# A change to a kernel

A Trainium2 kernel in Tile for eight cores. Each change is traced through the code before it is run; then its result is given, and at the end why.

## The inputs

From the reference program:

~~~python
D_MODEL = 2048
BATCH = 1
SEQ = 256
DEPTH = 1
RET_HEADS = 8
RET_DK = 128
RET_DV = 256
RET_CHUNK = 128
ROPE_BASE = 10000.0
SWA_Q_HEADS = 16
SWA_KV_HEADS = 4
SWA_HEAD_DIM = 64
SWA_WINDOW = 128
SWA_BLOCK = 128
D_FF = 5632
CONV_WIDTH = 3
RMS_EPS = 1e-6
RET_QK_W = RET_HEADS * RET_DK
RET_V_W = RET_HEADS * RET_DV
SWA_Q_W = SWA_Q_HEADS * SWA_HEAD_DIM
SWA_KV_W = SWA_KV_HEADS * SWA_HEAD_DIM
IN_WIDTHS = (RET_QK_W, RET_QK_W, RET_V_W, RET_V_W, SWA_Q_W, SWA_KV_W, SWA_KV_W, D_MODEL, D_MODEL)
IN_WIDTH = sum(IN_WIDTHS)
IN_SPLITS = tuple(int(s) for s in np.cumsum(IN_WIDTHS)[:-1])
kernel_name = "hybrid_retention_swa_sink_convffn"
_drawn_inputs = setup_float32
def setup_float32(seed: int = 0) -> dict:
    key = jax.random.key(0)
    ks = jax.random.split(key, 16)
    f = jnp.float32
    L = DEPTH
    def nrm(k, shape, scale):
        return jax.random.normal(k, shape, f) * scale
    return {
        "x": jax.random.normal(ks[0], (BATCH, SEQ, D_MODEL), f),
        "g_pre_mix": 1.0 + nrm(ks[1], (L, D_MODEL), 0.02),
        "w_in": nrm(ks[2], (L, D_MODEL, IN_WIDTH), D_MODEL ** -0.5),
        "w_ret_o": nrm(ks[3], (L, RET_V_W, D_MODEL), RET_V_W ** -0.5),
        "w_swa_o": nrm(ks[4], (L, SWA_Q_W, D_MODEL), SWA_Q_W ** -0.5),
        "w_out": nrm(ks[5], (L, D_MODEL, D_MODEL), D_MODEL ** -0.5),
        "swa_sinks": nrm(ks[6], (L, SWA_Q_HEADS), 0.5),
        "g_post_mix": 1.0 + nrm(ks[7], (L, D_MODEL), 0.02),
        "g_pre_ffn": 1.0 + nrm(ks[8], (L, D_MODEL), 0.02),
        "w_up": nrm(ks[9], (L, D_MODEL, 2 * D_FF), D_MODEL ** -0.5),
        "conv_w": nrm(ks[10], (L, CONV_WIDTH, 2 * D_FF), CONV_WIDTH ** -0.5),
        "conv_b": nrm(ks[11], (L, 2 * D_FF), 0.01),
        "w_down": nrm(ks[12], (L, D_FF, D_MODEL), D_FF ** -0.5),
        "g_post_ffn": 1.0 + nrm(ks[13], (L, D_MODEL), 0.02),
    }
def setup_float32(seed=0):
    import zlib
    import numpy as np
    out = dict(_drawn_inputs(seed))
    spreads = {}
    factors = {'swa_sinks': 5.094,
     'g_post_mix': 3.433,
     'g_pre_ffn': 3.452,
     'conv_b': 6.883,
     'g_post_ffn': 4.806}
    for name, (base, spread) in spreads.items():
        noise = np.random.default_rng([zlib.crc32(name.encode()), seed]).standard_normal(out[name].shape)
        drawn = base * np.exp(spread * noise) if base else spread * noise
        out[name] = __import__('jax').numpy.asarray(drawn.astype(out[name].dtype))
    for name, factor in factors.items():
        out[name] = (out[name] * factor).astype(out[name].dtype)
    return out
def setup_inputs():
    return {k: jnp.asarray(v).astype(jnp.bfloat16) for k, v in setup_float32(0).items()}
~~~

## The kernel

This version passes the check below.

~~~python
import ml_dtypes
import numpy as np
import concourse.bass as bass
from concourse import mybir
from concourse.replica_groups import get_hbm_peer
BF = mybir.dt.bfloat16
F32 = mybir.dt.float32
ACT = mybir.ActivationFunctionType
OP = mybir.AluOpType
AX = mybir.AxisListType
RG = [list(range(8))]
EPS = 1e-6
KT = 16
WAXES = ("core_a", "core_b", "hbm")
def input_shard_spec():
    return {
        "w_ret_o": (None, None, WAXES),
        "w_swa_o": (None, None, WAXES),
        "w_out": (None, WAXES, None),
        "w_down": (None, WAXES, None),
    }
def _tables():
    d = 128
    inv = 1.0 / (10000.0 ** (np.arange(0, d, 2, dtype=np.float64) / d))
    ang = np.arange(256, dtype=np.float64)[:, None] * inv[None, :]
    cos, sin = np.cos(ang).T, np.sin(ang).T
    trig = np.stack([cos, sin], axis=1).astype(np.float32)
    gam = 1.0 - 2.0 ** (-5.0 - np.arange(8, dtype=np.float64))
    k = np.arange(128)[:, None]
    q = np.arange(256)[None, :]
    rel = q - k
    dec = np.where(rel[None] >= 0, gam[:, None, None] ** np.maximum(rel, 0)[None], 0.0) * (128.0 ** -0.5)
    qi = np.arange(128)[:, None]
    kj = np.arange(128)[None, :]
    msk = np.zeros((128, 2, 128), np.float32)
    msk[:, 0] = np.where(kj > qi, 0.0, -1e30)
    msk[:, 1] = np.where(kj <= qi, 0.0, -1e30)
    ident = np.eye(128, dtype=np.float32)
    p = np.arange(128)
    blk = (p[:, None] // 8 == p[None, :] // 8).astype(np.float32) / 2048.0
    return trig.reshape(64, 512), dec.astype(np.float32), msk.reshape(128, 256), ident, blk
def kernel(tc, ins, outs):
    with (
        tc.sbuf_pool(name="wp", bufs=1) as wp,
        tc.sbuf_pool(name="sb", bufs=1) as sb,
        tc.sbuf_pool(name="tp", bufs=3) as tp,
        tc.psum_pool(name="ps", bufs=4) as pm,
        tc.psum_pool(name="pb", bufs=4) as pb,
    ):
        with tc.manual_schedule():
            _body(tc, ins, outs, wp, sb, tp, pm, pb)
def _body(tc, ins, outs, wp, sb, tp, pm, pb):
    nc = tc.nc
    x = ins["x"][0]
    w_in, w_up = ins["w_in"][0], ins["w_up"][0]
    w_ret_o, w_swa_o, w_out, w_down = (ins[n][0] for n in ("w_ret_o", "w_swa_o", "w_out", "w_down"))
    out = outs[0][0]
    V, S, T, G = nc.vector, nc.scalar, nc.tensor, nc.gpsimd
    trig_n, dec_n, msk_n, ident_n, blk_n = _tables()
    d_trig = nc.inline_tensor(trig_n, name="c_trig")
    d_dec = nc.inline_tensor(dec_n, name="c_dec")
    d_cst = nc.inline_tensor(np.concatenate([ident_n, blk_n], axis=1).astype(ml_dtypes.bfloat16), name="c_cst")
    d_msk = nc.inline_tensor(msk_n.astype(ml_dtypes.bfloat16), name="c_msk")
    def mm_ps(shape, dtype=F32):
        return pm.tile(shape, dtype, name="mm", tag="mm")
    def sbt(name, shape, dtype=BF, tag=None):
        return sb.tile(shape, dtype, name=name, tag=tag or name)
    def f256(name, shape=(128, 256)):
        return tp.tile(list(shape), F32, name=name, tag="f256", bufs=10)
    def b256(name):
        return tp.tile([128, 256], BF, name=name, tag="b256", bufs=5)
    xs = [sbt(f"x{h}", [128, 2048], tag=f"row{h}") for h in range(2)]
    cst = sbt("cst", [128, 256])
    grow = sbt("grow", [16, 128])
    msk = sbt("msk", [128, 256])
    trig = sbt("trig", [128, 2, 256], F32)
    idb = cst[:, 0:128]
    nc.sync.dma_start(out=xs[0][:], in_=x[0:128, :])
    nc.sync.dma_start(out=xs[1][:], in_=x[128:256, :])
    nc.scalar.dma_start(out=cst[:], in_=d_cst[:, :])
    nc.scalar.dma_start(out=grow[:], in_=ins["g_pre_mix"][0].rearrange("(k p) -> k p", p=128))
    nc.scalar.dma_start(out=trig[0:64], in_=d_trig[:, :].rearrange("p (t n) -> p t n", t=2))
    nc.scalar.dma_start(out=msk[:], in_=d_msk[:, :])
    ones = sbt("ones", [128, 128], F32)
    nhalf = sbt("nhalf", [128, 1], F32)
    sq0, sq1 = sbt("sq0", [128, 256]), sbt("sq1", [128, 256])
    V.memset(ones[:], 1.0)
    V.memset(nhalf[:], -0.5)
    V.memset(sq0[:], 0.0)
    V.memset(sq1[:], 0.0)
    e1 = [sbt(f"e1_{h}", [128, 8, 384]) for h in range(2)]
    r1 = [sbt(f"r1_{h}", [128, 8, 256]) for h in range(2)]
    h2 = [sbt(f"h2_{h}", [128, 8, 256]) for h in range(2)]
    r2 = [t[:, :, 0:256] for t in e1]
    yo = r1
    pidg = nc.gpsimd.partition_id()
    dec = sbt("dec", [128, 256], F32)
    snk = sbt("snk", [128, 2])
    pid = nc.sync.partition_id()
    odd, odd_v, odd_s = pid % 2, nc.vector.partition_id() % 2, nc.scalar.partition_id() % 2
    chain = []
    def ld(out, in_, depth=2, after=()):
        d = nc.sync.dma_start(out=out, in_=in_)
        deps = [chain[-depth]] if depth and len(chain) >= depth else []
        for a in (*deps, *after):
            tc.add_manual_dep(d.ins, a.ins.name,
                              mybir.DependencyInfo(mybir.DependencyClass.Sync, mybir.DependencyReason.DATA),
                              reason="load order")
        chain.append(d)
        return d
    def half_off(s, odd, unit):
        return odd * unit if s == 0 else unit - odd * unit
    def cols(base, width, idx, s):
        return w_in[bass.ds(half_off(s, odd, 1024), 1024), bass.ds(idx * width + base, width)].rearrange(
            "(k p) c -> p k c", p=128)
    wa0 = wp.tile([128, 8, 1024], BF, name="wa0", tag="wa0")
    wa1 = wp.tile([128, KT, 512], BF, name="wa1", tag="wa1")
    wa2 = wp.tile([128, KT, 512], BF, name="wa2", tag="wa2")
    wa3 = wp.tile([128, KT, 256], BF, name="wa3", tag="wa3")
    w_ro = wp.tile([128, 16, 256], BF, name="w_ro")
    w_so = wp.tile([128, 8, 256], BF, name="w_so")
    w_o = wp.tile([128, 2, 2048], BF, name="w_o")
    kvh = pid // 2
    w_sq, w_kv, w_k, w_q = wa0[:, :, 0:256], wa0[:, :, 256:384], wa0[:, :, 384:640], wa0[:, :, 640:896]
    w_vs, w_g, w_gr, w_gs = wa1[:, :, 0:256], wa2[:, :, 0:256], wa2[:, :, 256:512], wa3[:]
    ld(w_sq, cols(6144, 256, kvh, 0), 0)
    ld(wa0[:, :, 256:320], cols(7168, 64, kvh, 0), 0)
    ld(wa0[:, :, 320:384], cols(7424, 64, kvh, 0), 0)
    ld(w_k, cols(1024, 256, kvh, 0), 3)
    ld(w_q, cols(0, 256, kvh, 0), 3)
    for base, w in ((2048, w_vs), (4096, w_g), (7680, w_gr), (9728, w_gs)):
        for s in range(2):
            ld(w[:, s * 8:s * 8 + 8, :], cols(base, 256, pid, s), 3)
    sd = nc.sync.dma_start
    crow = sbt("crow", [44, 128])
    consts, crows = [], []
    def bcast_rows(name):
        t = sbt(name, [128, 256])
        g = ins[name][0].rearrange("(g c) -> g c", c=256)
        consts.append(lambda: sd(out=t[:], in_=g.partition_broadcast(16)))
        return t
    gpost, gpre = (bcast_rows(n) for n in ("g_post_mix", "g_pre_ffn"))
    xr = [sbt(f"xr{h}", [128, 256]) for h in range(2)]
    for h in range(2):
        consts.append(lambda h=h: sd(out=xr[h][:], in_=x[bass.ds(pid * 16 + h * 128, 16), :].rearrange(
            "a (g c) -> a g c", g=8)))
    gpost2 = bcast_rows("g_post_ffn")
    for src, nj, o in ((ins["conv_w"][0], 3, 0), (ins["conv_b"], 1, 33)):
        for s in range(2):
            r0 = o + s * 5 * nj
            crows.append(lambda src=src, nj=nj, s=s, r0=r0: nc.gpsimd.dma_start(
                out=crow[r0:r0 + 5 * nj, :],
                in_=src[:, bass.ds(pidg * 704 + 5632 * s, 640)].rearrange("j (b p) -> j b p", p=128)))
            r1_ = o + 10 * nj
            crows.append(lambda src=src, nj=nj, s=s, r0=r1_: nc.gpsimd.dma_start(
                out=crow[r0:r0 + nj, s * 64:s * 64 + 64], in_=src[:, bass.ds(pidg * 704 + 5632 * s + 640, 64)]))
    def some_consts(n):
        for _ in range(min(n, len(consts))):
            consts.pop(0)()
    for k0 in (0, 8):
        ld(w_ro[:, k0:k0 + 8, :], w_ret_o[k0 * 128:(k0 + 8) * 128, :].rearrange("(k p) c -> p k c", p=128))
    ld(w_so[:], w_swa_o.rearrange("(k p) c -> p k c", p=128))
    for kb in range(2):
        ld(w_o[:, kb, :], w_out[kb * 128:(kb + 1) * 128, :])
    w_u, w_d = [None] * 3, [None] * 3
    def ffn_loads():
        for i in range(3):
            c0 = (0, 256, 448)[i]
            t = w_u[i] = wp.tile([128, KT, 512], BF, name=f"w_u{i}", tag=f"wa{(0, 2, 1)[i]}")
            for k0 in (0, 8):
                for s in range(2):
                    yield lambda **kw: ld(
                        t[:, k0:k0 + 8, s * 256:s * 256 + 256],
                        w_up[k0 * 128:(k0 + 8) * 128, bass.ds(pid * 704 + (5632 * s + c0), 256)].rearrange(
                            "(k p) c -> p k c", p=128), **kw)
        for i in range(3):
            t = w_d[i] = wp.tile([128, 2, 2048], BF, name=f"w_d{i}", tag="wa3" if i == 2 else f"w_d{i}")
            if i == 2:
                G.memset(t[64:128, 1, :], 0.0)
            for j in range(2):
                kp = 64 if i == 2 and j == 1 else 128
                r0 = (2 * i + j) * 128
                yield lambda **kw: ld(t[0:kp, j, :], w_down[r0:r0 + kp, :], **kw)
    ffn_ld = ffn_loads()
    def load_more(n, after=()):
        for i in range(n):
            f = next(ffn_ld, None)
            if f is not None:
                f(after=after if i == 0 else ())
    hT = sbt("hT", [128, KT, 256])
    rbc = sbt("rbc", [128, 256], F32)
    trg = sbt("trg", [128, 2, 256], F32)
    gcol = sbt("gcol", [128, 16], F32)
    idf, blk = sbt("idf", [128, 128], F32), sbt("blk", [128, 128], F32)
    rstd, rstdh, ssx = (sbt(n, [128, 2], F32) for n in ("rstd", "rstdh", "ssx"))
    snkf = sbt("snkf", [128, 2], F32)
    snd = [sbt(f"snd{h}", [128, 384]) for h in range(2)]
    s0, s1 = sbt("s0", [128, 256]), sbt("s1", [128, 128])
    vv = [sbt(f"vv{h}", [128, 256]) for h in range(2)]
    sv = [sbt(f"sv{h}", [128, 2, 64]) for h in range(2)]
    skT = sbt("skT", [128, 256])
    thg = [sbt(f"thg{n}", [128, 2, 2, 128], F32) for n in range(2)]
    def exch(cc, i, dst, src, **kw):
        inc = cc.remote_dma_broadcast_einops(dst, src, remote_sem=cc.sems[i], **kw)
        cc.wait_inc(cc.sems[i], inc, acquire=[dst])
    def allgather(cc, i, dst, src):
        exch(cc, i, dst[:], src[:], repeat="R p f -> S p R f")
    def scatter(cc, sems, dst, src, h):
        exch(cc, sems[h], dst[:, :, h * 128:(h + 1) * 128],
             src[:, h * 1024:(h + 1) * 1024].rearrange("p (g c) -> p g c", g=8), rearrange="R (S a) g c -> S (a g) R c")
    def half_cols(w, nb):
        h, q = nb // 2, nb % 2
        return w.rearrange("p (g h c) -> p h g c", h=2, c=128)[:, h, 4 * q:4 * q + 4, :]
    fillers = []
    def fill(n):
        while n > 0 and fillers:
            try:
                n -= next(fillers[0])
            except StopIteration:
                fillers.pop(0)
    def drain(g):
        for _ in g:
            pass
        if g in fillers:
            fillers.remove(g)
    prcv = sbt("prcv", [128, 4, 256])
    def half_proj(psnd, w, i):
        p = pb.tile([128, 2, 256], F32, name="hp", tag="big")
        for b in range(2):
            for k in range(8):
                T.matmul(p[:, b, :], w[:, k, b * 128:(b + 1) * 128], hT[:, k, :], start=(k == 0), stop=(k == 7))
        S.copy(psnd[:, i:i + 1, :], p[:, bass.ds(1 - odd_s, 1), :])
        return p
    def own_sum(p, i):
        t = f256("ps")
        V.tensor_tensor(t[:].unsqueeze(1), p[:, bass.ds(odd_v, 1), :], prcv[:, i:i + 1, :], OP.add)
        return t
    def pair_send(cc, psnd, i, lo, hi):
        for arm in tc.SwitchCoreId([mybir.EngineType.Pool], n=128):
            peer = get_hbm_peer(arm.pa)
            cc.remote_dma(prcv[:, lo:hi, :], psnd[:, lo:hi, :], remote_sem=cc.sems[i], pid=peer.peer_pid,
                          routing_id=peer.peer_routing_id, dma_engine_mask=peer.peer_dma_mask)
        cc.wait_inc(cc.sems[i], 16, acquire=[prcv[:, lo:hi, :]])
    def gates(n, s):
        w = (w_gr, w_gs)[s]
        p = pb.tile([128, 2, 128], F32, name="gp", tag="big")
        for b in range(2):
            for k in range(KT):
                T.matmul(p[:, b, :], w[:, k, b * 128:(b + 1) * 128], hT[:, k, n * 128:(n + 1) * 128],
                         start=(k == 0), stop=(k == KT - 1))
                if (b, k) != (1, KT - 1):
                    yield 1
        gt = f256("gt", (128, 2, 128))
        V.tensor_tensor(gt[:], p[:], rbc[:, n * 128:(n + 1) * 128].unsqueeze(1).to_broadcast([128, 2, 128]), OP.mult)
        S.activation(thg[n][:, s], gt[:], ACT.Tanh, scale=0.5)
        yield 1
    def rope_a(p):
        a, b = f256("rope_a"), f256("rope_b")
        V.tensor_tensor(a[:], p[:], trg[:, 0, :], OP.mult)
        V.tensor_tensor(b[0:64, :], p[64:128, :], trg[64:128, 1, :], OP.mult)
        V.tensor_tensor(b[64:128, :], p[0:64, :], trg[0:64, 1, :], OP.mult)
        return a, b
    def rope(p, name):
        a, b = rope_a(p)
        q = sbt(name, [128, 256])
        V.tensor_tensor(q[:], a[:], b[:], OP.add)
        return q
    sw = {}
    def swa_scores(n):
        nk = 128 * (n + 1)
        p = mm_ps([128, 2, 256])
        for j, sq in enumerate((sq0, sq1)):
            T.matmul(p[:, j, 0:nk], sq[:, n * 128:(n + 1) * 128], skT[:, 0:nk], start=True, stop=True)
        mk = msk[:, 256 - nk:256].unsqueeze(1).to_broadcast([128, 2, nk])
        sc = tp.tile([128, 2, 256], F32, name="sc", tag="sm", bufs=4)
        V.scalar_tensor_tensor(sc[:, :, 0:nk], p[:, :, 0:nk], 0.125, mk, OP.mult, OP.add)
        sw[n] = dict(nk=nk, sc=sc)
    def swa_max(n):
        s = sw[n]
        nk, sc = s["nk"], s["sc"]
        m, d, nm = (tp.tile([128, 2], F32, name=i) for i in ("m", "d", "nm"))
        V.tensor_reduce(m[:], sc[:, :, 0:nk], AX.X, OP.max)
        V.tensor_tensor(m[:], m[:], snkf[:], OP.max)
        V.tensor_scalar(nm[:], m[:], -1.0, None, OP.mult)
        V.tensor_tensor(d[:], snkf[:], m[:], OP.subtract)
        e = tp.tile([128, 2, 256], F32, name="e", tag="sm", bufs=4)
        sm, es = (tp.tile([128, 2], F32, name=i) for i in ("smx", "es"))
        for j in range(2):
            S.activation(e[:, j, 0:nk], sc[:, j, 0:nk], ACT.Exp, bias=nm[:, j:j + 1], accum_out=sm[:, j:j + 1])
        S.activation(es[:], d[:], ACT.Exp)
        s.update(e=e, sm=sm, es=es)
    def swa_norm(n):
        s = sw[n]
        nk, e, sm, es = s["nk"], s["e"], s["sm"], s["es"]
        V.tensor_tensor(sm[:], sm[:], es[:], OP.add)
        V.reciprocal(sm[:], sm[:])
        pp = tp.tile([128, 2, 256], BF, name="pp", tag="smb", bufs=4)
        for j in range(2):
            V.tensor_scalar(pp[:, j, 0:nk], e[:, j, 0:nk], sm[:, j:j + 1], None, OP.mult)
        s["pp"] = pp
    def swa_trans(n):
        pp = sw[n]["pp"]
        pt = mm_ps([128, 2, 2, 128], BF)
        for j in range(2):
            for c in range(n + 1):
                T.transpose(pt[:, j, c, :], pp[:, j, c * 128:(c + 1) * 128], idb)
        pT = tp.tile([128, 2, 2, 128], BF, name="pT", tag="smb", bufs=4)
        S.copy(pT[:, :, 0:n + 1, :], pt[:, :, 0:n + 1, :])
        sw[n]["pT"] = pT
    def swa_out(n):
        pT = sw[n]["pT"]
        po = mm_ps([128, 2, 128])
        for j in range(2):
            for c in range(n + 1):
                T.matmul(po[:, j, :], sv[c][:].rearrange("p a c -> p (a c)"), pT[:, j, c, :],
                         start=(c == 0), stop=(c == n))
        S.copy(snd[n][0:64, 256:384], po[0:64, 0, :])
        S.copy(snd[n][64:128, 256:384], po[64:128, 1, :])
    rt_ = {}
    def ret_gate(n):
        p = mm_ps([128, 256])
        for k in range(KT):
            T.matmul(p[:], hT[:, k, n * 128:(n + 1) * 128], w_g[:, k, :], start=(k == 0), stop=(k == KT - 1))
        th, g2 = f256("th"), f256("g2")
        S.activation(th[:], p[:], ACT.Tanh, scale=rstdh[:, n:n + 1])
        V.scalar_tensor_tensor(g2[:], th[:], 1.0, p[:], OP.add, OP.mult)
        rt_.setdefault(n, {}).update(g2=g2)
    def ret_out(n):
        po = mm_ps([128, 256])
        if n == 0:
            T.matmul(po[:], s0[:, 0:128], vv[0][:], start=True, stop=True)
        else:
            T.matmul(po[:], s0[:, 128:256], vv[0][:], start=True, stop=False)
            T.matmul(po[:], s1[:], vv[1][:], start=False, stop=True)
        ss = tp.tile([128, 1], F32, name="ss")
        jk = b256("jk")
        S.activation(jk[:], po[:], ACT.Square, accum_out=ss[:])
        V.tensor_scalar(ss[:], ss[:], 1.0 / 256, EPS, OP.mult, OP.add)
        G.tensor_tensor(ss[:], ss[:], nhalf[:], OP.pow)
        rt_.setdefault(n, {}).update(po=po, ss=ss)
    def ret_scale(n):
        r = rt_[n]
        ss = r["ss"]
        V.tensor_tensor(ss[:], ss[:], rstdh[:, n:n + 1], OP.mult)
        rt = b256("rt")
        V.scalar_tensor_tensor(rt[:], r["po"][:], ss[:], r["g2"][:], OP.mult, OP.mult)
        r["rt"] = rt
    def ret_trans(n):
        rt = rt_[n]["rt"]
        pt = mm_ps([128, 2, 128], BF)
        for c in range(2):
            T.transpose(pt[:, c, :], rt[:, c * 128:(c + 1) * 128], idb)
        marks[f"snd{n}"] = V.tensor_copy(snd[n][:, 0:256], pt[:].rearrange("p a c -> p (a c)"))
    mxs, marks = {}, {}
    def mix_in(n):
        pr = mm_ps([128, 2, 128])
        for b in range(2):
            for k in range(16):
                T.matmul(pr[:, b, :], w_ro[:, k, b * 128:(b + 1) * 128],
                         e1[n][:, k // 2, (k % 2) * 128:(k % 2 + 1) * 128], start=(k == 0), stop=(k == 15))
            yield
        m1 = f256("m1", (128, 2, 128))
        V.scalar_tensor_tensor(m1[:], thg[n][:, 0], 1.0, pr[:], OP.add, OP.mult)
        yield
        psw = mm_ps([128, 2, 128])
        for b in range(2):
            for k in range(8):
                T.matmul(psw[:, b, :], w_so[:, k, b * 128:(b + 1) * 128],
                         e1[n][:, k, 256:384], start=(k == 0), stop=(k == 7))
        yield
        m2 = f256("m2", (128, 2, 128))
        V.scalar_tensor_tensor(m2[:], thg[n][:, 1], 1.0, psw[:], OP.add, OP.mult)
        yield
        mx = tp.tile([128, 2, 128], BF, name="mx", tag="b256", bufs=5)
        V.tensor_tensor(mx[:], m1[:], m2[:], OP.add)
        mxs[n] = mx
        yield
    def evict4(part, nb, pw, scale=None, at=None):
        at = nb if at is None else at
        o = part[:, at * 512:(at + 1) * 512]
        if nb % 2 == 0:
            return S.copy(o, pw[:]) if scale is None else S.activation(o, pw[:], ACT.Copy, scale=scale)
        return V.tensor_copy(o, pw[:]) if scale is None else V.tensor_scalar(o, pw[:], scale, None, OP.mult)
    def mix_out(cc, n, act_only=False):
        mx = mxs[n]
        part = sbt(f"part{n}", [128, 2048], tag=f"row{n}")
        for nb in range(4):
            pw = pb.tile([128, 512], F32, name="big", tag="big")
            for kb in range(2):
                T.matmul(pw[:].rearrange("p (g c) -> p g c", g=4), mx[:, kb, :], half_cols(w_o[:, kb, :], nb),
                         start=(kb == 0), stop=(kb == 1))
            last = evict4(part, 0 if act_only else nb, pw, 0.5, nb)
            marks[f"ev{n}{nb}"] = last
            if nb % 2:
                scatter(cc, (2 + 2 * n, 3 + 2 * n), r1[n], part, nb // 2)
            yield
        marks[f"rs{n}"] = last
        yield
    def rowsum(src):
        py = mm_ps([128, 256])
        for r in range(8):
            T.matmul(py[:], idb, src[:, r, :], start=(r == 0), stop=(r == 7))
        return py
    def rowstat(src, on_dve=False):
        jk = b256("jk2")
        ss = tp.tile([128, 1], F32, name="ss2")
        rs = tp.tile([128, 1], F32, name="rs2")
        if on_dve:
            V.scalar_tensor_tensor(jk[:], src, 1.0, src, OP.mult, OP.mult, accum_out=ss[:])
        else:
            S.activation(jk[:], src, ACT.Square, accum_out=ss[:])
        yield rs
        pss = mm_ps([128, 1])
        T.matmul(pss[:], blk[:], ss[:], start=True, stop=True)
        V.tensor_scalar(rs[:], pss[:], EPS, None, OP.add)
        G.tensor_tensor(rs[:], rs[:], nhalf[:], OP.pow)
        yield rs
    x2 = [sbt(f"x2_{n}", [128, 256], F32) for n in range(2)]
    def norm1(cc, n):
        py = rowsum(r1[n])
        st = rowstat(py[:])
        next(st)
        t = f256("t1")
        V.tensor_tensor(t[:], py[:], gpost[:], OP.mult)
        yield
        rs = next(st)
        yield
        V.scalar_tensor_tensor(x2[n][:], t[:], rs[:], xr[n][:], OP.mult, OP.add)
        st = rowstat(x2[n][:], True)
        next(st)
        yield
        rs = next(st)
        yield
        hh = b256("hh")
        V.scalar_tensor_tensor(hh[:], x2[n][:], rs[:], gpre[:], OP.mult, OP.mult)
        yield
        pt = mm_ps([128, 2, 128], BF)
        for c in range(2):
            T.transpose(pt[:, c, :], hh[:, c * 128:(c + 1) * 128], idb)
        s2 = sbt(f"s2_{n}", [128, 256])
        marks[f"ag{n}"] = V.tensor_copy(s2[:].rearrange("p (b g a) -> p b g a", b=2, g=8), pt[:].rearrange("p b (a g) -> p b g a", g=8))
        allgather(cc, 6 + n, h2[n], s2)
        yield
    ust = sbt("us", [128, 11, 258], tag="us")
    us = [ust[:, b, :] for b in range(11)]
    aT = [sbt(f"aT{h}", [128, 6, 128]) for h in range(2)]
    cc_ = sbt("ccol", [128, 44], F32)
    warm = sbt("warm", [128, 1], F32)
    def ccol(j, b):
        if b < 10:
            c = (j * 5 if j < 3 else 33) + b % 5 + (b // 5) * (15 if j < 3 else 5)
        else:
            c = 30 + j if j < 3 else 43
        return cc_[:, c:c + 1]
    cvs, pend, hold = {}, [], [False]
    def later(f):
        pend.append(f)
        if not hold[0]:
            let_go()
    def let_go(n=99):
        for _ in range(min(n, len(pend))):
            pend.pop(0)()
    def up_block(n, b):
        if b < 10:
            c = b % 5
            t = w_u[c // 2]
            o = (64 if c == 4 else (c % 2) * 128) + (b // 5) * 256
        else:
            t, o = w_u[2], 192
        p = pb.tile([128, 128], F32, name="up", tag="big")
        for k in range(KT):
            g, cb_ = k // 2, k % 2
            T.matmul(p[:], t[:, k, o:o + 128], h2[n][:, :, cb_ * 128 + g * 16:cb_ * 128 + g * 16 + 16],
                     start=(k == 0), stop=(k == KT - 1))
            if k == 7:
                yield
        o = n * 128
        S.copy(us[b][:, o + 2:o + 130], p[:])
        c0, c1, c2 = (tp.tile([128, 128], F32, name=i, tag="f128", bufs=16) for i in ("c0", "c1", "c2"))
        S.activation(c0[:], p[:], ACT.Identity, scale=ccol(2, b), bias=ccol(3, b))
        cvs[n, b] = c2
        def conv():
            V.scalar_tensor_tensor(c1[:], us[b][:, o + 1:o + 129], ccol(1, b), c0[:], OP.mult, OP.add)
            V.scalar_tensor_tensor(c2[:], us[b][:, o:o + 128], ccol(0, b), c1[:], OP.mult, OP.add)
        later(conv)
    def up_gen(n, b):
        m = 128 if b < 5 else 64
        if b < 5:
            yield from up_block(n, b + 5)
            yield
            yield from up_block(n, b)
            cg, cv = cvs[n, b + 5][:], cvs[n, b][:]
        else:
            yield from up_block(n, 10)
            cm = cvs[n, 10]
            cv, cg = cm[0:64, :], cm[64:128, :]
        ge = tp.tile([128, 128], F32, name="ge", tag="f128", bufs=16)
        def glu():
            S.activation(ge[0:m, :], cg, ACT.Gelu_apprx_tanh)
            V.tensor_tensor(aT[n][0:m, b, :], ge[0:m, :], cv, OP.mult)
        later(glu)
        yield
    def up_pairs(n, *bs):
        for b in bs:
            yield from up_gen(n, b)
    def run(g, n=99):
        for _ in range(n):
            try:
                next(g)
            except StopIteration:
                return
    pds = {}
    def ffn_down(n, nb):
        if n not in pds:
            pds[n] = sbt(f"pard{n}", [128, 2048], tag=f"row{n}")
        parts = 2 if (n, nb) == (1, 3) else 1
        ng = 4 // parts
        for i in range(parts):
            pw = pb.tile([128, ng, 128], F32, name="big", tag="big")
            for kb in range(6):
                T.matmul(pw[:], aT[n][:, kb, :], half_cols(w_d[kb // 2][:, kb % 2, :], nb)[:, i * ng:(i + 1) * ng, :],
                         start=(kb == 0), stop=(kb == 5))
            o = pds[n][:, nb * 512 + i * ng * 128:nb * 512 + (i + 1) * ng * 128]
            (S.copy if nb % 2 == 0 or i else V.tensor_copy)(o, pw[:].rearrange("p g c -> p (g c)"))
    def norm2(c2_, n):
        ss = tp.tile([128, 2], F32, name="ssh")
        rs = tp.tile([128, 1], F32, name="rs2")
        t = f256("t1")
        jk = b256("jk2")
        for h in range(2):
            c = slice(h * 128, h * 128 + 128)
            py = mm_ps([128, 128])
            for r in range(8):
                T.matmul(py[:], idb, r2[n][:, r, c], start=(r == 0), stop=(r == 7))
            S.activation(jk[:, c], py[:], ACT.Square, accum_out=ss[:, h:h + 1])
            V.tensor_tensor(t[:, c], py[:], gpost2[:, c], OP.mult)
            yield
        pss = mm_ps([128, 1])
        for h in range(2):
            T.matmul(pss[:], blk[:], ss[:, h:h + 1], start=(h == 0), stop=(h == 1))
        V.tensor_scalar(rs[:], pss[:], EPS, None, OP.add)
        G.tensor_tensor(rs[:], rs[:], nhalf[:], OP.pow)
        yield
        o = sbt(f"o_{n}", [128, 256])
        V.scalar_tensor_tensor(o[:], t[:], rs[:], x2[n][:], OP.mult, OP.add)
        og = out[n * 128:(n + 1) * 128, :].rearrange("(r a) (g c) -> (a g) r c", a=16, g=8)
        step = 128 if n == 0 else 32
        for i in range(128 // step):
            ps = slice(i * step, (i + 1) * step)
            exch(c2_, 4 + n + i, yo[n][ps], o[ps], repeat="R p f -> S p R f")
            (nc.scalar if n and i % 2 == 0 else nc.sync).dma_start(out=og[ps], in_=yo[n][ps])
        yield
    with tc.collective(replica_groups=RG, sems=10, shared_outs=[t[:] for t in (*e1, *r1, *h2, prcv)]) as cc:
        nc.gpsimd.dma_start(out=dec[:], in_=d_dec[bass.ds(pidg, 1), :, :].rearrange("o p n -> p (o n)"))
        nc.gpsimd.dma_start(out=snk[:], in_=ins["swa_sinks"][0, bass.ds(pidg * 2, 2)].partition_broadcast(128))
        V.tensor_copy(idf[:], cst[:, 0:128])
        junk = sbt("junk", [128, 2048], tag="us")
        def stat(h):
            V.tensor_scalar(rstd[:, h:h + 1], ssx[:, h:h + 1], 1.0 / 2048, EPS, OP.mult, OP.add)
            G.tensor_tensor(rstd[:, h:h + 1], rstd[:, h:h + 1], nhalf[:], OP.pow)
        for h in range(2):
            S.activation(junk[:], xs[h][:], ACT.Square, accum_out=ssx[:, h:h + 1])
        S.copy(trig[64:128, 0, :], trig[0:64, 0, :])
        S.activation(trig[64:128, 1, :], trig[0:64, 1, :], ACT.Copy, scale=-1.0)
        pts = {}
        for h in range(2):
            for kk in range(2):
                pt = (pm if h == 0 else pb).tile([128, 8, 128], BF, name="xt", tag="mm" if h == 0 else "big")
                for j in range(8):
                    k = kk * 8 + j
                    T.transpose(pt[:, j, :], xs[h][:, k * 128:(k + 1) * 128], idb)
                if h == 0 and kk == 0:
                    pg = mm_ps([128, 16], BF)
                    T.transpose(pg[:], grow[:], idb[0:16, 0:16])
                    V.tensor_copy(gcol[:], pg[:])
                V.tensor_tensor(hT[:, bass.ds(half_off(kk, odd_v, 8), 8), h * 128:(h + 1) * 128], pt[:],
                                gcol[:, kk * 8:kk * 8 + 8].unsqueeze(2).to_broadcast([128, 8, 128]), OP.mult)
                if h == 1:
                    stat(kk)
        psnd = sbt("psnd", [128, 4, 256], tag="us")
        psq = half_proj(psnd, w_sq, 0)
        for h in range(2):
            dg = tp.tile([128, 128], F32, name="dg", tag="f128", bufs=16)
            V.tensor_scalar(dg[:], idf[:], rstd[:, h:h + 1], None, OP.mult)
            pr_ = mm_ps([128, 128])
            T.matmul(pr_[:], ones[:], dg[:], start=True, stop=True)
            S.copy(rbc[:, h * 128:(h + 1) * 128], pr_[:])
        V.tensor_scalar(rstdh[:], rstd[:], 0.5, None, OP.mult)
        V.tensor_tensor(trg[:], trig[:], rbc[:].unsqueeze(1).to_broadcast([128, 2, 256]), OP.mult)
        V.tensor_copy(snkf[:], snk[:])
        pkv = mm_ps([128, 256])
        for k in range(8):
            T.matmul(pkv[:], w_kv[:, k, :], hT[:, k, :], start=(k == 0), stop=(k == 7))
        S.copy(psnd[:, 1, :], pkv[:])
        pair_send(cc, psnd, 8, 0, 2)
        pk = half_proj(psnd, w_k, 2)
        pq = half_proj(psnd, w_q, 3)
        pair_send(cc, psnd, 9, 2, 4)
        t = own_sum(psq, 0)
        V.tensor_tensor(sq0[0:64, :], t[0:64, :], rbc[0:64, :], OP.mult)
        V.tensor_tensor(sq1[64:128, :], t[64:128, :], rbc[64:128, :], OP.mult)
        t = f256("ps")
        V.tensor_tensor(t[:], pkv[:], prcv[:, 1, :], OP.add)
        V.tensor_tensor(skT[0:64, :], t[0:64, :], rbc[0:64, :], OP.mult)
        V.tensor_tensor(skT[64:128, :], t[0:64, :], rbc[0:64, :], OP.mult)
        svT = b256("svT")
        V.tensor_tensor(svT[64:128, :], t[64:128, :], rbc[64:128, :], OP.mult)
        def vs_gen(h):
            p = mm_ps([128, 256])
            for k in range(KT):
                T.matmul(p[:], hT[:, k, h * 128:(h + 1) * 128], w_vs[:, k, :], start=(k == 0), stop=(k == KT - 1))
                if k == 7:
                    yield
            S.activation(vv[h][:], p[:], ACT.Copy, scale=rstd[:, h:h + 1])
            yield
        vs0, vs1 = vs_gen(0), vs_gen(1)
        run(vs0)
        swa_scores(0)
        swa_max(0)
        kT = rope(own_sum(pk, 2), "kT")
        run(vs1, 1)
        swa_scores(1)
        qT = rope(own_sum(pq, 3), "qT")
        swa_norm(0)
        run(vs1)
        p = mm_ps([128, 256])
        T.matmul(p[:], kT[:, 0:128], qT[:], start=True, stop=True)
        V.tensor_tensor(s0[:], p[:], dec[:], OP.mult)
        p = mm_ps([128, 128])
        T.matmul(p[:], kT[:, 128:256], qT[:, 128:256], start=True, stop=True)
        V.tensor_tensor(s1[:], p[:], dec[:, 0:128], OP.mult)
        for h in range(2):
            p = mm_ps([128, 64], BF)
            T.transpose(p[:], svT[64:128, h * 128:(h + 1) * 128], idb[64:128, 64:128])
            V.tensor_copy(sv[h][:], p[:].unsqueeze(1).to_broadcast([128, 2, 64]))
        swa_max(1)
        ret_gate(0)
        ret_out(0)
        swa_trans(0)
        swa_norm(1)
        swa_out(0)
        ret_scale(0)
        swa_trans(1)
        ret_out(1)
        fillers += [gates(0, 0), gates(0, 1), gates(1, 0), gates(1, 1)]
        fill(12)
        ret_trans(0)
        allgather(cc, 0, e1[0], snd[0])
        for f in crows:
            f()
        swa_out(1)
        fill(52)
        V.tensor_copy(blk[:], cst[:, 128:256])
        fill(20)
        some_consts(4)
        load_more(2)
        m0 = mix_in(0)
        run(m0)
        ret_gate(1)
        mo = mix_out(cc, 0)
        run(mo, 1)
        ret_scale(1)
        run(mo)
        ret_trans(1)
        allgather(cc, 1, e1[1], snd[1])
        load_more(4, [marks["snd1"]])
        fill(34)
        n1, m0, mo = norm1(cc, 0), mix_in(1), mix_out(cc, 1, True)
        run(n1, 1)
        fill(200)
        run(n1, 1)
        S.activation(warm[:], nhalf[:], ACT.Gelu_apprx_tanh)
        run(m0, 1)
        run(n1, 1)
        run(m0, 1)
        run(n1, 1)
        run(m0, 2)
        run(n1, 1)
        run(m0, 1)
        run(n1)
        run(m0)
        run(mo)
        load_more(4, [marks["ev12"]])
        pc = mm_ps([128, 44], BF)
        T.transpose(pc[:], crow[:], idb[0:44, 0:44])
        V.tensor_copy(cc_[:], pc[:])
        V.memset(ust[:, :, 0:2], 0.0)
        for t in aT:
            G.memset(t[64:128, 5, :], 0.0)
        n1 = norm1(cc, 1)
        u = up_pairs(0, 0, 1, 2, 3)
        hold[0] = True
        run(u, 2)
        run(n1, 1)
        run(u, 1)
        run(n1, 1)
        let_go(1)
        run(u, 3)
        run(n1, 1)
        run(u, 1)
        run(n1, 1)
        run(u, 2)
        run(n1)
        load_more(99, [marks["ag1"]])
        some_consts(99)
        let_go()
        hold[0] = False
        run(u)
    with tc.collective(replica_groups=RG, sems=9, shared_outs=[t[:] for t in (*e1, *r1)]) as cc:
        run(up_pairs(1, 0, 1))
        V.tensor_copy(w_u[2][:, :, 256:320], w_u[2][:, :, 448:512])
        run(up_pairs(0, 4, 5))
        run(up_pairs(1, 2, 3))
        for nb in range(4):
            ffn_down(0, nb)
            if nb % 2:
                scatter(cc, (0, 1), r2[0], pds[0], nb // 2)
        run(up_pairs(1, 4, 5))
        n2 = norm2(cc, 0)
        run(n2, 2)
        ffn_down(1, 0)
        run(n2, 1)
        ffn_down(1, 1)
        run(n2)
        scatter(cc, (2, 3), r2[1], pds[1], 0)
        ffn_down(1, 2)
        ffn_down(1, 3)
        scatter(cc, (2, 3), r2[1], pds[1], 1)
        run(norm2(cc, 1))
~~~

## The check

Each version is built for the chip and then run in the instruction-level simulator with its race detector on. The run must end, and the outputs must be finite and agree with the reference within bounds. A version can fail by a data race, a semaphore race, a deadlock, NaN or inf, wrong values, a read of memory that it has not written, or a refusal by the build. The simulator fills memory that was never written with NaN and refuses most reads of bytes that still belong to an earlier tile. Tile gives a tile its slot at its first write; tiles of one tag take their slots in the order in which the code first writes them, while other ready work may be reordered; a deadlock over slots is found when the kernel is built.

## Change 1, to the kernel above

~~~diff
--- before.py
+++ after.py
@@ -83,11 +83,9 @@
     nc.scalar.dma_start(out=msk[:], in_=d_msk[:, :])
     ones = sbt("ones", [128, 128], F32)
     nhalf = sbt("nhalf", [128, 1], F32)
-    sq0, sq1 = sbt("sq0", [128, 256]), sbt("sq1", [128, 256])
+    sqT = sbt("sqT", [128, 256])
     V.memset(ones[:], 1.0)
     V.memset(nhalf[:], -0.5)
-    V.memset(sq0[:], 0.0)
-    V.memset(sq1[:], 0.0)
     e1 = [sbt(f"e1_{h}", [128, 8, 384]) for h in range(2)]
     r1 = [sbt(f"r1_{h}", [128, 8, 256]) for h in range(2)]
     h2 = [sbt(f"h2_{h}", [128, 8, 256]) for h in range(2)]
@@ -192,7 +190,7 @@
     trg = sbt("trg", [128, 2, 256], F32)
     gcol = sbt("gcol", [128, 16], F32)
     idf, blk = sbt("idf", [128, 128], F32), sbt("blk", [128, 128], F32)
-    rstd, rstdh, ssx = (sbt(n, [128, 2], F32) for n in ("rstd", "rstdh", "ssx"))
+    rstd, rstdh, rstd8, ssx = (sbt(n, [128, 2], F32) for n in ("rstd", "rstdh", "rstd8", "ssx"))
     snkf = sbt("snkf", [128, 2], F32)
     snd = [sbt(f"snd{h}", [128, 384]) for h in range(2)]
     s0, s1 = sbt("s0", [128, 256]), sbt("s1", [128, 128])
@@ -231,8 +229,8 @@
                 T.matmul(p[:, b, :], w[:, k, b * 128:(b + 1) * 128], hT[:, k, :], start=(k == 0), stop=(k == 7))
         S.copy(psnd[:, i:i + 1, :], p[:, bass.ds(1 - odd_s, 1), :])
         return p
-    def own_sum(p, i):
-        t = f256("ps")
+    def own_sum(p, i, t=None):
+        t = f256("ps") if t is None else t
         V.tensor_tensor(t[:].unsqueeze(1), p[:, bass.ds(odd_v, 1), :], prcv[:, i:i + 1, :], OP.add)
         return t
     def pair_send(cc, psnd, i, lo, hi):
@@ -254,14 +252,11 @@
         V.tensor_tensor(gt[:], p[:], rbc[:, n * 128:(n + 1) * 128].unsqueeze(1).to_broadcast([128, 2, 128]), OP.mult)
         S.activation(thg[n][:, s], gt[:], ACT.Tanh, scale=0.5)
         yield 1
-    def rope_a(p):
+    def rope(p, name):
         a, b = f256("rope_a"), f256("rope_b")
-        V.tensor_tensor(a[:], p[:], trg[:, 0, :], OP.mult)
+        G.tensor_tensor(a[:], p[:], trg[:, 0, :], OP.mult)
         V.tensor_tensor(b[0:64, :], p[64:128, :], trg[64:128, 1, :], OP.mult)
         V.tensor_tensor(b[64:128, :], p[0:64, :], trg[0:64, 1, :], OP.mult)
-        return a, b
-    def rope(p, name):
-        a, b = rope_a(p)
         q = sbt(name, [128, 256])
         V.tensor_tensor(q[:], a[:], b[:], OP.add)
         return q
@@ -269,11 +264,12 @@
     def swa_scores(n):
         nk = 128 * (n + 1)
         p = mm_ps([128, 2, 256])
-        for j, sq in enumerate((sq0, sq1)):
-            T.matmul(p[:, j, 0:nk], sq[:, n * 128:(n + 1) * 128], skT[:, 0:nk], start=True, stop=True)
+        for j in range(2):
+            T.matmul(p[:, j, 0:nk], sqT[j * 64:j * 64 + 64, n * 128:(n + 1) * 128], skT[j * 64:j * 64 + 64, 0:nk],
+                     start=True, stop=True)
         mk = msk[:, 256 - nk:256].unsqueeze(1).to_broadcast([128, 2, nk])
         sc = tp.tile([128, 2, 256], F32, name="sc", tag="sm", bufs=4)
-        V.scalar_tensor_tensor(sc[:, :, 0:nk], p[:, :, 0:nk], 0.125, mk, OP.mult, OP.add)
+        V.scalar_tensor_tensor(sc[:, :, 0:nk], p[:, :, 0:nk], rstd8[:, n:n + 1], mk, OP.mult, OP.add)
         sw[n] = dict(nk=nk, sc=sc)
     def swa_max(n):
         s = sw[n]
@@ -558,8 +554,6 @@
         def stat(h):
             V.tensor_scalar(rstd[:, h:h + 1], ssx[:, h:h + 1], 1.0 / 2048, EPS, OP.mult, OP.add)
             G.tensor_tensor(rstd[:, h:h + 1], rstd[:, h:h + 1], nhalf[:], OP.pow)
-        for h in range(2):
-            S.activation(junk[:], xs[h][:], ACT.Square, accum_out=ssx[:, h:h + 1])
         S.copy(trig[64:128, 0, :], trig[0:64, 0, :])
         S.activation(trig[64:128, 1, :], trig[0:64, 1, :], ACT.Copy, scale=-1.0)
         pts = {}
@@ -573,12 +567,25 @@
                     pg = mm_ps([128, 16], BF)
                     T.transpose(pg[:], grow[:], idb[0:16, 0:16])
                     V.tensor_copy(gcol[:], pg[:])
-                V.tensor_tensor(hT[:, bass.ds(half_off(kk, odd_v, 8), 8), h * 128:(h + 1) * 128], pt[:],
-                                gcol[:, kk * 8:kk * 8 + 8].unsqueeze(2).to_broadcast([128, 8, 128]), OP.mult)
-                if h == 1:
-                    stat(kk)
+                o = hT[:, bass.ds(half_off(kk, odd_s if (h, kk) == (0, 1) else odd_v, 8), 8), h * 128:(h + 1) * 128]
+                if (h, kk) == (0, 1):
+                    for j in range(8):
+                        S.activation(hT[:, bass.ds(half_off(kk, odd_s, 8) + j, 1), 0:128], pt[:, j:j + 1, :], ACT.Copy,
+                                     scale=gcol[:, 8 + j:9 + j])
+                else:
+                    V.tensor_tensor(o, pt[:], gcol[:, kk * 8:kk * 8 + 8].unsqueeze(2).to_broadcast([128, 8, 128]),
+                                    OP.mult)
+        for h in range(2):
+            S.activation(junk[:], xs[h][:], ACT.Square, accum_out=ssx[:, h:h + 1])
+            stat(h)
         psnd = sbt("psnd", [128, 4, 256], tag="us")
         psq = half_proj(psnd, w_sq, 0)
+        pkv = mm_ps([128, 256])
+        for k in range(8):
+            T.matmul(pkv[:], w_kv[:, k, :], hT[:, k, :], start=(k == 0), stop=(k == 7))
+        S.copy(psnd[:, 1, :], pkv[:])
+        pair_send(cc, psnd, 8, 0, 2)
+        pk = half_proj(psnd, w_k, 2)
         for h in range(2):
             dg = tp.tile([128, 128], F32, name="dg", tag="f128", bufs=16)
             V.tensor_scalar(dg[:], idf[:], rstd[:, h:h + 1], None, OP.mult)
@@ -586,25 +593,16 @@
             T.matmul(pr_[:], ones[:], dg[:], start=True, stop=True)
             S.copy(rbc[:, h * 128:(h + 1) * 128], pr_[:])
         V.tensor_scalar(rstdh[:], rstd[:], 0.5, None, OP.mult)
+        V.tensor_scalar(rstd8[:], rstd[:], 0.125, None, OP.mult)
         V.tensor_tensor(trg[:], trig[:], rbc[:].unsqueeze(1).to_broadcast([128, 2, 256]), OP.mult)
         V.tensor_copy(snkf[:], snk[:])
-        pkv = mm_ps([128, 256])
-        for k in range(8):
-            T.matmul(pkv[:], w_kv[:, k, :], hT[:, k, :], start=(k == 0), stop=(k == 7))
-        S.copy(psnd[:, 1, :], pkv[:])
-        pair_send(cc, psnd, 8, 0, 2)
-        pk = half_proj(psnd, w_k, 2)
         pq = half_proj(psnd, w_q, 3)
         pair_send(cc, psnd, 9, 2, 4)
-        t = own_sum(psq, 0)
-        V.tensor_tensor(sq0[0:64, :], t[0:64, :], rbc[0:64, :], OP.mult)
-        V.tensor_tensor(sq1[64:128, :], t[64:128, :], rbc[64:128, :], OP.mult)
-        t = f256("ps")
-        V.tensor_tensor(t[:], pkv[:], prcv[:, 1, :], OP.add)
-        V.tensor_tensor(skT[0:64, :], t[0:64, :], rbc[0:64, :], OP.mult)
-        V.tensor_tensor(skT[64:128, :], t[0:64, :], rbc[0:64, :], OP.mult)
-        svT = b256("svT")
-        V.tensor_tensor(svT[64:128, :], t[64:128, :], rbc[64:128, :], OP.mult)
+        own_sum(psq, 0, sqT)
+        kvs = b256("kvs")
+        V.tensor_tensor(kvs[:], pkv[:], prcv[:, 1, :], OP.add)
+        G.tensor_tensor(skT[64:128, :], kvs[0:64, :], rbc[0:64, :], OP.mult)
+        V.tensor_tensor(skT[0:64, :], kvs[0:64, :], rbc[0:64, :], OP.mult)
         def vs_gen(h):
             p = mm_ps([128, 256])
             for k in range(KT):
@@ -614,56 +612,57 @@
             S.activation(vv[h][:], p[:], ACT.Copy, scale=rstd[:, h:h + 1])
             yield
         vs0, vs1 = vs_gen(0), vs_gen(1)
+        fillers += [gates(0, 0), gates(0, 1), gates(1, 0), gates(1, 1)]
         run(vs0)
         swa_scores(0)
         swa_max(0)
+        run(vs1)
+        swa_scores(1)
+        for h in range(2):
+            p = mm_ps([128, 64], BF)
+            T.transpose(p[:], kvs[64:128, h * 128:(h + 1) * 128], idb[64:128, 64:128])
+            V.tensor_scalar(sv[h][:], p[:].unsqueeze(1).to_broadcast([128, 2, 64]), rstd[:, h:h + 1], None, OP.mult)
+        swa_norm(0)
         kT = rope(own_sum(pk, 2), "kT")
-        run(vs1, 1)
-        swa_scores(1)
         qT = rope(own_sum(pq, 3), "qT")
-        swa_norm(0)
-        run(vs1)
+        swa_max(1)
+        ret_gate(0)
+        swa_trans(0)
         p = mm_ps([128, 256])
         T.matmul(p[:], kT[:, 0:128], qT[:], start=True, stop=True)
         V.tensor_tensor(s0[:], p[:], dec[:], OP.mult)
         p = mm_ps([128, 128])
         T.matmul(p[:], kT[:, 128:256], qT[:, 128:256], start=True, stop=True)
         V.tensor_tensor(s1[:], p[:], dec[:, 0:128], OP.mult)
-        for h in range(2):
-            p = mm_ps([128, 64], BF)
-            T.transpose(p[:], svT[64:128, h * 128:(h + 1) * 128], idb[64:128, 64:128])
-            V.tensor_copy(sv[h][:], p[:].unsqueeze(1).to_broadcast([128, 2, 64]))
-        swa_max(1)
-        ret_gate(0)
-        ret_out(0)
-        swa_trans(0)
         swa_norm(1)
         swa_out(0)
+        fill(8)
+        ret_out(0)
+        swa_trans(1)
+        fill(8)
         ret_scale(0)
-        swa_trans(1)
+        swa_out(1)
         ret_out(1)
-        fillers += [gates(0, 0), gates(0, 1), gates(1, 0), gates(1, 1)]
-        fill(12)
+        fill(8)
         ret_trans(0)
         allgather(cc, 0, e1[0], snd[0])
+        ret_gate(1)
+        ret_scale(1)
+        fill(8)
+        ret_trans(1)
+        allgather(cc, 1, e1[1], snd[1])
         for f in crows:
             f()
-        swa_out(1)
-        fill(52)
+        fill(32)
         V.tensor_copy(blk[:], cst[:, 128:256])
-        fill(20)
         some_consts(4)
         load_more(2)
         m0 = mix_in(0)
         run(m0)
-        ret_gate(1)
         mo = mix_out(cc, 0)
-        run(mo, 1)
-        ret_scale(1)
+        fill(12)
         run(mo)
-        ret_trans(1)
-        allgather(cc, 1, e1[1], snd[1])
-        load_more(4, [marks["snd1"]])
+        load_more(4, [marks["ev03"]])
         fill(34)
         n1, m0, mo = norm1(cc, 0), mix_in(1), mix_out(cc, 1, True)
         run(n1, 1)
@@ -678,9 +677,10 @@
         run(n1, 1)
         run(m0, 1)
         run(n1)
+        load_more(2, [marks["ag0"]])
         run(m0)
         run(mo)
-        load_more(4, [marks["ev12"]])
+        load_more(2, [marks["ev12"]])
         pc = mm_ps([128, 44], BF)
         T.transpose(pc[:], crow[:], idb[0:44, 0:44])
         V.tensor_copy(cc_[:], pc[:])
~~~

### Trace

1. The hunks, in order.
- `sq0`, `sq1` and their zero memsets become one `sqT` [128,256] bf16.
- `rstd8` [128,2] F32 is added.
- `own_sum` can take a target tile.
- `rope` does its first product on GpSimd.
- `swa_scores` contracts over 64 partitions per head and scales by `rstd8`.
- Squares and `stat` move after the transposes. The (0,1) hT block goes to ScalarE.
- `pkv`, `pair_send` 8 and `pk` move ahead of `rbc`.
- `svT` becomes `kvs`, with the rstd scale applied after the transpose.
- Fillers, gates, `ret_gate(1)` and the second allgather are reordered.
- The `load_more` calls get the marks `ev03` and `ag0`.

2. Arithmetic of the scores. `own_sum(psq, 0, sqT)` writes the unscaled sum. `skT` carries the key scale `rbc` on both halves. The query scale enters as `rstd8[:, n:n + 1]`, indexed by the query on the partition, and includes 0.125. The old form was (q·rbc)(k·rbc)·0.125, so the values match up to rounding. `rstd8` is written by VectorE after `rstd` and before the first score.

3. Arithmetic of the values. `kvs[64:128]` is transposed against `idb[64:128, 64:128]`, giving tokens on partitions. `rstd[:, h:h + 1]` then scales each token, with output [128,2,64]. `kvs[:]` is written whole before both uses, so nothing unwritten is read.

4. Is the ScalarE hT block legal? For (0,1), `half_off(1, odd_s, 8) + j` is 8+j or j. `pt[:, j:j + 1, :]` and the output are both [128,1,128]. The scale `gcol[:, 8 + j:9 + j]` was filled in trip (0,0). Together the four blocks cover all 16 k-slots for both token halves.

5. Tag `us`, one slot. `junk` is now first written after the transposes, still before the first `S.copy` into `psnd`. `ust` comes much later. The order junk, psnd, ust is kept.

6. GpSimd operands. In `rope`, `p` is an `f256` SBUF tile, so no PSUM operand reaches GpSimd. For `skT[64:128, :]` from `kvs[0:64, :]`, both inputs start at partition 0 and the output at 64. The Trainium skill does not say whether a GpSimd output may start elsewhere than its inputs, so a small doubt stays. The printed lines give no refusal.

7. Tag `big`, four banks. The h=1 transposes take two, `psq` and `pk` the others, and `pq` follows once a transpose tile is evicted. All three projection tiles are read by `own_sum` before the first `fill`. Each gate yields 31+1 = 32 units. The four `fill(8)` calls complete gates(0,0), and `fill(32)` completes gates(0,1), so `thg[0]` is whole before `mix_in(0)`. `fill(12)` then leaves gates(1,0) open across the four `pw` tiles. Does that block? It holds one slot while the `pw` tiles recycle three, because each is evicted by instructions preceding the gate's rest.

8. Tag `mm`, four banks. `pkv` is held while two `pr_` tiles pass. `po` of `ret_out(0)` is held over `swa_trans(1)` to `ret_scale(0)`, and `po` of `ret_out(1)` over `ret_trans(0)` and `ret_gate(1)` to `ret_scale(1)`. There are never four held tiles awaiting a later TensorE instruction. In `smb` the order is pp0, pT0, pp1, pT1, four slots for four tiles.

9. Sends and loads. `snd[0]` has its last 128 columns from `swa_out(0)` before allgather 0, and `snd[1]` has them from `swa_out(1)` before allgather 1. `marks["ev03"]` is set by the full `run(mo)`, and `marks["ag0"]` by `run(n1)`. The piece counts 2+4+2+2 equal the old 2+4+4. The `w_u1` load waits for gates(1,0) to finish, which needs nothing from the sync queue.

10. The score matmuls. The new lines are `T.matmul(p[:, j, 0:nk], sqT[j * 64:j * 64 + 64, ...], skT[j * 64:j * 64 + 64, 0:nk], start=True, stop=True)`. For j=0 the operands start at partition 0, so the row tile is rows 0–63. For j=1 they start at 64, so it is rows 64–127. Both write all 128 output partitions.

11. Which banks? `p = mm_ps([128, 2, 256])` is F32, 2·256·4 = 2048 bytes per partition, exactly one bank. For n=0, j=0 writes bytes 0–511 and j=1 bytes 1024–1535. For n=1 they write 0–1023 and 1024–2047. The columns are disjoint, but the bank and all four quadrants are shared.

12. Does anything order the pair? Both sit on TensorE with nothing between them. The Trainium skill's TensorE page says matmuls on different row groups run concurrently, with starts about 4 ns apart. Completion in program order does not separate their writes in time. Its PSUM page states that different row tiles cannot access one bank at the same time, and that software must synchronise them. Measured pairs raised `PSUM_COLLISION`, with disjoint columns no protection. Tile gives two TensorE instructions in one tensor queue order only, which is not enough across row tiles.

13. Did the earlier form have this pair? `sq0` and `sq1` were zero-padded to 128 partitions, so both matmuls used the whole array and shared no concurrent row tiles. Removing the padding opens the conflict. The `kvs` transposes do not repeat it, since each has its own PSUM tile.

14. Weighing. Values, slots, loads and sends close. The adjacent row-tile writes into one bank at `swa_scores(0)`, repeated at `swa_scores(1)`, have no ordering line and occur on every schedule. The GpSimd partition shift is a lesser doubt. The forecast is a PSUM bank conflict reported between the two score matmuls. The remaining uncertainty is whether the detector models row tiles.

Verdict before the run: it fails with a data race (chance of passing: 36 in 100).

### Result

The version failed with a data race.

~~~text
concourse.bass_interp.WorkerRaceCondition: Worker process crashed during simulation: 3 (exit code 1), 4 (exit code 1)
Worker 3 raised bass_rust.PsumBankConflict: PSUM bank conflict (core 2): PE WRITE(mm_632) and the earlier PE WRITE(mm_632) both use PSUM bank 3, partitions 0-31, and nothing orders them: the earlier instruction is PE instruction #214 and engine PE is only synchronized with PE instructions through #180. PSUM collision: two Tensor Engine matmuls from different row tiles (stationary operands at SBUF partitions 0 and 64, tiling mode 64x128) write the same PSUM bank quadrant (partitions 0-127 and 0-127) without ordering. The PE array runs different row tiles of one tiling mode concurrently; on trn2 [cut]
Prior Instruction I-633 :  PE Matmult wait:S[DVE_88]>=18 out=[dt.float32@mm_632_set:[[512, 128], [1, 128]]] in=[dt.bfloat16@skT_194_set:[[256, 64], [1, 128]], dt.bfloat16@sqT_125_set:[[256, 64], [1, 128]]] start_tensor_calc=True stop_tensor_calc=True tile_size=(64, 128) tile_position=(0, 0) ldweights=False  update:S[PE_88]++1 layer=timed_kernel
Current Instruction I-634 :  PE Matmult wait:S[Pool_88]>=3 out=[dt.float32@mm_632_set+256:[[512, 128], [1, 128]]] in=[dt.bfloat16@skT_194_set+16384:[[256, 64], [1, 128]], dt.bfloat16@sqT_125_set+16384:[[256, 64], [1, 128]]] start_tensor_calc=True stop_tensor_calc=True tile_size=(64, 128) tile_position=(64, 0) ldweights=False  update:S[PE_88]++1 layer=timed_kernel
Prior Instruction Traceback:
File "kernel.py", line 51, in kernel
_body(tc, ins, outs, wp, sb, tp, pm, pb)
File "kernel.py", line 617, in _body
swa_scores(0)
File "kernel.py", line 268, in swa_scores
T.matmul(p[:, j, 0:nk], sqT[j * 64:j * 64 + 64, n * 128:(n + 1) * 128], skT[j * 64:j * 64 + 64, 0:nk],
~~~

## Trying a fix

Step 12 found this. `mm_632` is the shared `p` of `swa_scores(0)`; I-633 (j=0, row tile at 0) and I-634 (j=1, at 64) both write bank 3, and PE is synchronized only through #180, before #214. Each head needs its own PSUM tile, also in `swa_scores(1)`.

~~~diff
--- before.py
+++ after.py
@@ -264,11 +264,12 @@
     def swa_scores(n):
         nk = 128 * (n + 1)
-        p = mm_ps([128, 2, 256])
+        ps2 = [mm_ps([128, 256]) for _ in range(2)]
         for j in range(2):
-            T.matmul(p[:, j, 0:nk], sqT[j * 64:j * 64 + 64, n * 128:(n + 1) * 128], skT[j * 64:j * 64 + 64, 0:nk],
+            T.matmul(ps2[j][:, 0:nk], sqT[j * 64:j * 64 + 64, n * 128:(n + 1) * 128], skT[j * 64:j * 64 + 64, 0:nk],
                      start=True, stop=True)
-        mk = msk[:, 256 - nk:256].unsqueeze(1).to_broadcast([128, 2, nk])
+        mk = msk[:, 256 - nk:256]
         sc = tp.tile([128, 2, 256], F32, name="sc", tag="sm", bufs=4)
-        V.scalar_tensor_tensor(sc[:, :, 0:nk], p[:, :, 0:nk], rstd8[:, n:n + 1], mk, OP.mult, OP.add)
+        for j in range(2):
+            V.scalar_tensor_tensor(sc[:, j, 0:nk], ps2[j][:, 0:nk], rstd8[:, n:n + 1], mk, OP.mult, OP.add)
         sw[n] = dict(nk=nk, sc=sc)
     def swa_max(n):
~~~

Two live `mm` tiles never share a bank, so the row tiles may overlap. Each call now takes two of the four `mm` slots; the tiles before them are evicted by instructions that need no later matmul, so no slot deadlock follows. The kernel stopped at the first scores, so a fault in the later reordering or in the values may still show. That is the main risk; the values agree by the trace. Chance of passing: 82 in 100.

The patched version passed the check.

The pass confirms that with one `mm_ps([128, 256])` per head nothing is left to report in either `swa_scores` call, though the patched version was not run on a chip. It cures the fault and keeps the 64-row contractions and their overlap. It gives up the single `V.scalar_tensor_tensor` over both heads and takes a second `mm` slot. A real wait between the two matmuls would also serve, but would forbid their overlap.

## Why change 1 failed

The rule is on the Trainium skill's PSUM page: different row tiles may not write one bank and quadrant at the same time, and software must keep them apart. TensorE program order does not. The earlier kernel was protected by zero-padded `sq0` and `sq1`, whose matmuls used the whole array. A chip is probably exposed as well: the page reports measured error 1004 for such pairs, at four or more fp32 columns per matmul.

The trace in hindsight. Steps 10 to 13 decided the case, and they hold but for one sentence of step 12.

In step 12, "disjoint columns no protection" joins two measurements: the page tested disjoint columns on pairs of different engines. The message, with outputs 256 elements apart, shows the checker applying it to row tiles.

The result settles step 14's doubt whether the detector models row tiles. Step 6's doubt about a GpSimd output starting at partition 64 is answered for the build and simulator only, since the patched version keeps `G.tensor_tensor(skT[64:128, :], kvs[0:64, :], rbc[0:64, :], OP.mult)`.

To carry over. Where matmuls contract over a slice of the partitions, as when a change removes zero padding, compare the start partitions of those that write one PSUM bank and quadrant with nothing but queue order between them. Different row tiles of one tiling mode there need separate banks or quadrants, or a real wait or an explicit drain between them, even when their output columns are disjoint.
